# A change to a kernel

A Trainium2 kernel in raw Bass. Each change is traced through the code before it is run; then its result is given, and at the end why.

## The inputs

From the reference program:

~~~python
D_MODEL = 1024
BATCH = 1
SEQ = 1024
DEPTH = 1
N_MLSTM_HEADS = 4
MLSTM_WIDTH = D_MODEL // 2
V_HEAD_DIM = MLSTM_WIDTH // N_MLSTM_HEADS
QK_HEAD_DIM = V_HEAD_DIM // 2
QK_WIDTH = N_MLSTM_HEADS * QK_HEAD_DIM
N_GATES = 4 * N_MLSTM_HEADS
CHUNK = 128
N_FOURIER_GROUPS = 4
FOURIER_WIDTH = D_MODEL - MLSTM_WIDTH
FOURIER_GROUP_DIM = FOURIER_WIDTH // N_FOURIER_GROUPS
MIX_WIDTH = MLSTM_WIDTH + FOURIER_WIDTH
IN_SPLITS = [QK_WIDTH, QK_WIDTH, MLSTM_WIDTH, MLSTM_WIDTH, FOURIER_WIDTH, N_GATES]
IN_COLS = sum(IN_SPLITS)
D_FF = 4 * D_MODEL
N_MOD = 6
ALPHA = (2 * DEPTH) ** 0.25
BETA = (8 * DEPTH) ** -0.25
LN_EPS = 1e-5
_first_inputs = first_inputs
_narrow_inputs = first_inputs
DEPTH_2 = 2
N_HEADS = 8
QK_NOPE = 128
QK_ROPE = 64
V_HEAD = 128
Q_LORA = 384
KV_LORA = 256
ATTN_WIDTH = N_HEADS * V_HEAD
ROPE_THETA = 10000.0
Q_BLOCK = 128
CONV_WIDTH = D_MODEL
CONV_K = 31
RMS_EPS = 1e-6
N_MIXERS = 2
N_MLA = (DEPTH_2 + 1) // 2
N_CONV = DEPTH_2 // 2
HEAD_DIM = 64
def setup_inputs(seed=0):
    out = dict(first_inputs(seed))
    for name, value in second_inputs(seed + 1).items():
        if name != "x":
            out[name + "_2"] = value
    for name, value in third_inputs(seed + 2).items():
        if name != "x":
            out[name + "_3"] = value
    return out
def setup_inputs(seed=0):
    import zlib
    import numpy as np
    out = dict(_drawn_inputs(seed))
    spreads = {}
    factors = {}
    for name, (base, spread) in spreads.items():
        noise = np.random.default_rng([zlib.crc32(name.encode()), seed]).standard_normal(out[name].shape)
        drawn = base * np.exp(spread * noise) if base else spread * noise
        out[name] = __import__('jax').numpy.asarray(drawn.astype(out[name].dtype))
    for name, factor in factors.items():
        out[name] = (out[name] * factor).astype(out[name].dtype)
    return out
~~~

## The kernel

This version passes the check below. Parts that the changes do not touch are left out, as marked.

~~~python
from contextlib import ExitStack
import concourse.bass as bass
from concourse import mybir
F32 = mybir.dt.float32
I32 = mybir.dt.int32
ALU = mybir.AluOpType
ACT = mybir.ActivationFunctionType
AX = mybir.AxisListType
P = 128
SEQ = 1024
D = 1024
NT = SEQ // P
# ... lines 13 to 18 left out
class Steps:
# ... lines 20 to 25 left out
    def after(self, i, name):
        return self.sem, self.base + i * len(self.names) + (self.names.index(name) + 1)
# ... lines 28 to 59 left out
def build(nc, io, out):
    with ExitStack() as ctx:
# ... lines 62 to 79 left out
        cols = sb("cols", [P, 896])
        small = sb("small", [P, 96])
        bank = ctx.enter_context(nc.psum_tensor("bank", [P, 8, HALF], F32))
        def par(name, m=0, n=1):
            return params[:, PARAM_AT[name] + m:PARAM_AT[name] + m + n]
        eps_ln = par("eps", 0)
        eps_rms = par("eps", 1)
        weights_landed = [sem(f"weights_landed{s}") for s in range(RING)]
        products_done = sem("products_done")
        banks_free = sem("banks_free")
        params_landed = sem("params_landed")
        x_landed = [sem(f"x_landed{m}") for m in range(DT)]
        ones_ready = sem("ones_ready")
        out_written = [sem(f"out_written{n}") for n in range(2)]
        def steps(tag, names, rounds=1):
            return Steps(sem(tag), names, rounds)
        def order(first, last):
            for p in range(first, last, 2):
                for h in range(2):
                    for m in (p, p + 1):
                        yield m, h
        def count(name, m, h):
            return 2 * START[name][0] + 4 * (m // 2) + 2 * h + m % 2 + 1
        def stream(sp, name):
            t0, n, chunks = START[name]
            for m in range(n):
                t = t0 + m
                if t >= RING:
                    sp.wait_ge(products_done, MM_LEAD + 4 * ((t - RING) // 2) + 4)
                sp.dma_start(ring[:, t % RING, 0:chunks * P], io[name][m]).then_inc(weights_landed[t % RING], 16)
        def landed(eng, s, t):
            if isinstance(t, int):
                eng.wait_ge(weights_landed[s % RING], 16 * (t // RING + 1))
            else:
                eng.wait_ge(weights_landed[s % RING], (t - s) * (16 // RING) + 16 * (s // RING + 1))
        def apart(eng):
            eng.nop(nofuse=True)
        def linear(pe, name, rhs, first=0, last=None, ready=None, between=None):
            t0, n, chunks = START[name]
            for m, h in order(first, n if last is None else last):
                s = t0 + m
                if h == 0:
                    landed(pe, s, s)
                pe.wait_ge(banks_free, EV_LEAD + count(name, m, h) - 4)
                for k in range(chunks):
                    if between and (m, h, k) in between:
                        between[m, h, k]()
                    if ready and m == first:
                        pe.wait_ge(*ready(k, h))
                    mm = nc.tensor.matmul(bank[:, 2 * (m % 2) + h, :], ring[:, s % RING, k * P:(k + 1) * P],
                                          rhs(k)[:, h * HALF:(h + 1) * HALF],
                                          start=(k == 0), stop=(k == chunks - 1), skip_group_check=bool(between))
                mm.then_inc(products_done, 1)
        def take(eng, name, op, first=0, last=None, between=None):
            for m, h in order(first, START[name][1] if last is None else last):
                eng.wait_ge(products_done, MM_LEAD + count(name, m, h))
                op(bank[:, 2 * (m % 2) + h, :], m, h).then_inc(banks_free, 1)
                if between:
                    between(m, h)
        def taken(name, m=None):
            t0, n, _ = START[name]
            return banks_free, 2 * (t0 + (n if m is None else m)) + EV_LEAD
        def took(name, m, h):
            return banks_free, EV_LEAD + count(name, m, h)
        def half_of(t, m, h):
            return t[:, m, h * HALF:(h + 1) * HALF]
        def place(m, h):
            return 4 * (m // 2) + 2 * h + m % 2 + 1
        norm_kinds = {}
        def norm_steps(slot, kind, names):
            if (slot, kind) not in norm_kinds:
                norm_kinds[slot, kind] = [sem(f"norm{slot}_{kind}"), 0]
            shared = norm_kinds[slot, kind]
            made = Steps(shared[0], names, 1, shared[1])
            shared[1] += len(made.names)
            return made
        class Norm:
            def __init__(self, tag, slot, banks=(4, 6), n=DT, centred=False, affine=False, rows=False, total=False, twin=None, pairs=None, outside=False, bare=False):
                self.slot, self.banks, self.n, self.centred, self.affine = slot, banks, n, centred, affine
                self.rows, self.total, self.twin = rows, total, twin
# ... lines 160 to 165 stand in the diff
                    self.stat = norm_steps(slot, "stat", "0 1")
                    self.std = norm_steps(slot, "std", "msq0 mean0 0 msq1 mean1 1" if centred else "0 1")
                    self.small = norm_steps(slot, "small", " ".join((f"var{j} floor{j} " if centred else "") + f"rstd{j}" for j in range(2)))
                else:
                    if not outside:
                        self.squared = norm_steps(slot, "squared", " ".join(f"{m}_{h}" for m, h in pairs))
                        kinds = ("s", "q") if centred and not total else ("q",)
                        self.summed = norm_steps(slot, "summed", " ".join(f"{w}{m}_{h}" for m, h in pairs for w in kinds if m))
                    self.stat = norm_steps(slot, "stat", "0 1")
                    names = "moved{0} msq{0} var{0} floor{0} rstd{0}" if centred else "rstd{0}"
                    names = "moved{0} once{0} twice{0} rstd{0} both{0}" if twin else names
                    self.small = norm_steps(slot, "small", " ".join(names.format(j) for j in range(2)))
                    self.std = norm_steps(slot, "std", "0 1")
                    self.spread = norm_steps(slot, "spread", "0 1")
                if bare:
                    return
                self.out = norm_steps(slot, "out", " ".join((f"c{jk} " if centred else "") + f"o{jk}" for jk in halves))
                if affine:
                    self.done = norm_steps(slot, "affine", " ".join(halves))
            def col(self, what, j):
                return norm_cols[:, self.slot % 2, 16 * j + 4 * what:16 * j + 4 * what + 4]
            def ready(self, k, j):
                return self.done.after(0, f"{j}_{k}") if self.affine else self.out.after(0, f"o{j}_{k}")
            def all(self):
                return self.done.all() if self.affine else self.out.all()
        def norm_square(act, N, m, h, src, ready, scale=1.0):
            act.wait_ge(*ready)
            if m == 0:
                dst = N.sq_sum[:, h, :]
            else:
                dst = bank[:, N.banks[0] + h, :]
                if m > 1:
                    act.wait_ge(*N.summed.after(0, f"q{m - 1}_{h}"))
            nc.scalar.activation(dst, src, ACT.Square, scale=scale).then_inc(*N.squared.did(f"{m}_{h}"))
        def norm_add(v, N, m, h, src=None, src0=None, ready=None):
            if m == 0:
                return
            if src is not None:
                v.wait_ge(*ready)
                if m > 1:
                    v.wait_ge(*N.summed.after(0, f"s{m - 1}_{h}"))
                nc.vector.tensor_tensor(N.sum[:, h, :], src0 if m == 1 else N.sum[:, h, :], src, ALU.add
                                        ).then_inc(*N.summed.did(f"s{m}_{h}"))
            v.wait_ge(*N.squared.after(0, f"{m}_{h}"))
            if m > 1:
                v.wait_ge(*N.summed.after(0, f"q{m - 1}_{h}"))
            nc.vector.tensor_tensor(N.sq_sum[:, h, :], N.sq_sum[:, h, :], bank[:, N.banks[0] + h, :], ALU.add
                                    ).then_inc(*N.summed.did(f"q{m}_{h}"))
        def norm_stat(pe, N, j):
            if N is ln_conv:
                pe.wait_ge(*conv_sums.all())
            else:
                pe.wait_ge(*N.summed.after(0, f"q{N.n - 1}_{j}"))
            for what, sums in enumerate((N.sq_sum, N.sum) if N.centred else (N.sq_sum,)):
                for c in range(4):
                    mm = nc.tensor.matmul(bank[:, N.banks[0] + j, 4 * what + c:4 * what + c + 1],
                                          sums[:, j, c * P:(c + 1) * P], mean_of[:, 0:1], start=True, stop=True)
            mm.then_inc(*N.stat.did(f"{j}"))
        def norm_std(act, N, j, eps):
            if N.centred:
                act.wait_ge(*N.small.after(0, f"floor{j}"))
                src = N.col(2, j)
            elif N.twin:
                act.wait_ge(*N.small.after(0, f"twice{j}"))
                src = N.col(2, j)
            else:
                act.wait_ge(*N.stat.after(0, f"{j}"))
                src = bank[:, N.banks[0] + j, 0:4]
            nc.scalar.activation(N.col(3, j), src, ACT.Sqrt, bias=eps, scale=float(DT) / N.n).then_inc(*N.std.did(f"{j}"))
        def norm_rstd(v, N, j):
            if N.centred:
                v.wait_ge(*N.stat.after(0, f"{j}"))
                nc.vector.tensor_copy(norm_cols[:, N.slot % 2, 16 * j:16 * j + 8], bank[:, N.banks[0] + j, 0:8]
                                      ).then_inc(*N.small.did(f"moved{j}"))
                v.wait_ge(*N.small.after(0, f"moved{j}"))
                nc.vector.tensor_tensor(N.col(2, j), N.col(1, j), N.col(1, j), ALU.mult).then_inc(*N.small.did(f"msq{j}"))
                v.wait_ge(*N.small.after(0, f"msq{j}"))
                nc.vector.tensor_tensor(N.col(2, j), N.col(0, j), N.col(2, j), ALU.subtract).then_inc(*N.small.did(f"var{j}"))
                v.wait_ge(*N.small.after(0, f"var{j}"))
                nc.vector.tensor_scalar(N.col(2, j), N.col(2, j), 0.0, None, ALU.max).then_inc(*N.small.did(f"floor{j}"))
# ... lines 246 to 322 left out
        class Seven:
            def __init__(self, pairs, sums, bank0, vector):
                self.pairs, self.sums, self.bank0 = pairs, sums, bank0
                n = len(pairs)
# ... lines 327 to 332 left out
            def tile(self, j, which):
                name, pair = self.pairs[j]
# ... lines 335 to 404 left out
        if 1 in BLOCKS:
# ... lines 406 to 424 left out
            ln_out = Norm("ln_out", 0, centred=True, affine=True,
                          pairs=[(m, 0) for m in range(7)] + [(0, 1), (1, 1), (2, 1), (7, 0)] + [(m, 1) for m in range(3, 8)])
# ... lines 427 to 469 left out
            seven_ff = Seven(ff_pairs, [sums_in(X[:, 6:8, :]), kept.rearrange("p (s n) -> p s n", s=4)], 4,
                             lambda j: "c11 v w c22 c12 c21" if ff_pairs[j][0][0] == "u" else "t11 v w t22 t12 t21")
            rhs_up = in_sequence("seven_operands", "t3 t2 t1 t4")
            rhs_down = in_sequence("seven_operands", "t3 t2 t1 t4", 4 * FF_GROUPS)
            hid_restored = sem("hid_restored")
            t3_up, t2_up, t4_up = (fours(X[:, n:n + 2, :]) for n in (0, 2, 4))
            t3_down, t2_down, t4_down = (fours(B[:, n:n + 2, :]) for n in (0, 2, 4))
            down_part = B[:, 7, :].rearrange("p (n t) -> p n t", n=2)
            def last_summed(m, h):
                return taken("down3", 6) if m < 6 else took("down3", m, h)
            def up_done(g, q, n):
                return banks_free, EV_LEAD + 2 * START[f"up{g}"][0] + 4 * q + n
            gate_w = Cf[:, 0:SEQ].rearrange("p (k n) -> p k n", k=DT)
            chan_dft = kept[:, 0:2 * P]
            spectra = Hf[:, 0:4 * SEQ].rearrange("p (s g n) -> p s g n", s=4, g=4)
            folded = norm_sums.rearrange("p w j t -> p (w j) t")
            folded_in = [kept[:, 2 * P + g * HALF:2 * P + (g + 1) * HALF] if g < 2 else folded[:, g, :] for g in range(4)]
            middle = small[:, 0:4]
            def position_done(g):
                return (products_done, MM_LEAD + 2 * START["dft"][0] + 8) if g == 3 else position_dft.after(0, f"g{g}")
            R = 64
            RC = 36
            row = lambda k: Cf[0:R, k * SEQ:(k + 1) * SEQ]
            r_i, r_z, r_t, r_f, r_b, r_c, r_r, r_wi = (row(k) for k in range(8))
            r_m, r_wk, r_em = r_z, r_i, r_f
            chunked = lambda r: r.rearrange("p (c s) -> p c s", s=P)
            sel_head = kept[0:R, 0:8 * P].rearrange("p (n q) -> p n q", n=8)
            sel_pair = kept[0:R, 8 * P:12 * P].rearrange("p (n q) -> p n q", n=4)
            causal = kept[:, 12 * P:14 * P].rearrange("p (d q) -> p d q", d=2)
            token_cols = cols[:, 0:3 * NT * RC].rearrange("p (k c r) -> p k c r", k=3, c=NT)
            ends = small[0:R, 8:48].rearrange("p (k c) -> p k c", k=5)
            decays = small[:, 48:80].rearrange("p (n c) -> p n c", n=4)
            recips = small[:, 80:96].rearrange("p (k h) -> p k h", k=4)
            at = 0
            def carve(n, shape=None, **kw):
                nonlocal at
                at += n
                return Cf[:, at - n:at].rearrange(shape, **kw) if shape else Cf[:, at - n:at]
            keys_bd = carve(1024, "p (d h s) -> p d h s", d=2, h=4)
            weights_t = carve(512)
            probs_t = [norm_room[:, 512 * n:512 * n + 512] for n in range(2)]
            values = [carve(516, "p (h v) -> p h v", h=4) for _ in range(2)]
            queries = [carve(256, "p (q t) -> p q t", q=2) for _ in range(2)]
            keys_tok = [carve(512, "p (h k) -> p h k", h=4) for _ in range(2)]
            cell = carve(1032, "p (d h v) -> p d h v", d=2, h=4)
            assert at <= 5632
            sums = Hf.rearrange("p (d c n) -> p d c n", d=2, c=NT)
            head_cols = Cf[:, 5632:6144]
            head_stats = head_cols[:, 0:48].rearrange("p (b h k) -> p b h k", b=2, h=4)
            at_ripe = {c: n for n, c in enumerate(ripe)}
            head_mv = head_cols[:, 64:128].rearrange("p (n h k) -> p n h k", n=NT, h=4)
            head_std = head_cols[:, 128:160].rearrange("p (n h) -> p n h", n=NT)
            head_rstd = head_cols[:, 160:192].rearrange("p (n h) -> p n h", n=NT)
            head_bias = head_cols[:, 192:224].rearrange("p (n h) -> p n h", n=NT)
            turn_bank = {3: 4, 2: 5, 1: 6, 0: 7, 4: 4, 5: 5, 6: 6, 7: 7}
            def cell_of(n):
                i, d = n // 2, n % 2
                c = i if d == 0 else NT - 1 - i
                return i, d, c, slice(c * P, (c + 1) * P)
        def chain_tensor(pe, name, N1, N2):
            def sums(j, *tiles_):
                for k in tiles_:
                    chain_sum(pe, N2, j, k, half_of(C, k, j), half_of(X, k, j))
            pe.wait_ge(*taken(name))
            sums(0, 0, 1, 2)
            norm_stat(pe, N1, 1)
            sums(0, 3, 4)
            norm_spread(pe, N1, 1)
            sums(0, 5, 6, 7)
            sums(1, *range(DT))
        def chain_scalar(act, name, N1, N2, eps1, eps2, gain, bias, summed, gain2=None, bias2=None):
            def affine(j, *tiles_):
                for k in tiles_:
                    norm_affine(act, N1, j, k, half_of(X, k, j), gain(k), bias(k))
                    chain_square(act, N2, j, k, half_of(C, k, j), half_of(X, k, j), N1.done.after(0, f"{j}_{k}"))
            def affine2(j, *tiles_):
                if N2.affine:
                    for k in tiles_:
                        norm_affine(act, N2, j, k, half_of(H, k, j), gain2(k), bias2(k))
            for m, h in N1.pairs:
# ... lines 550 to 556 stand in the diff
            affine(0, 5, 6, 7)
            affine(1, 0, 1, 2, 3)
            chain_std(act, N2, 0, eps2)
            affine(1, 4, 5, 6, 7)
            affine2(0, 0, 1, 2, 3)
            chain_std(act, N2, 1, eps2)
            affine2(0, 4, 5, 6, 7)
            affine2(1, *range(DT))
        def chain_vector(v, name, N1, N2, evict, summed, gain2=None):
            def first(j, *tiles_):
                for k in tiles_:
                    norm_out(v, N1, j, k, half_of(X, k, j), half_of(C, k, j))
            def second(j, *tiles_):
                for k in tiles_:
                    if k == 0 and j == 0:
                        v.wait_ge(*N1.done.all())
                    norm_out(v, N2, j, k, half_of(H, k, j), half_of(X, k, j), gain2(k) if gain2 else None)
            def sum_until(m, h):
                while to_sum:
                    a, b = to_sum.pop(0)
                    norm_add(v, N1, a, b, half_of(C, a, b), half_of(C, 0, b), summed(a, b))
                    if (a, b) == (m, h):
                        break
            to_sum = list(N1.pairs)
            def between(m, h):
                evict(m, h)
                sum_until(m, h)
                if (m, h) == (6, 0) and to_sum[0][1]:
                    sum_until(2, 1)
                if (m, h) == (7, 0):
                    if to_sum[0] == (3, 1):
                        sum_until(4, 1)
                    norm_rstd(v, N1, 0)
                if (m, h) == (6, 1):
                    first(0, 0, 1)
            def rest():
                first(0, 2, 3, 4)
                norm_rstd(v, N1, 1)
                first(0, 5, 6, 7)
                first(1, 0, 1, 2, 3)
                chain_rstd(v, N2, 0)
                first(1, 4, 5, 6, 7)
                second(0, 0, 1, 2, 3)
                chain_rstd(v, N2, 1)
                second(0, 4, 5, 6, 7)
                second(1, *range(DT))
            return between, rest
        def b1_sync(sp):
            def ada(n):
                if n >= 16:
                    sp.wait_ge(*ada_dve.after(0, f"tile{n - 5}"))
                if n >= 4:
                    sp.wait_ge(ada_landed[n % 4], 16 * (n // 4))
                sp.dma_start(ada_slot(n), io["ada"][ada_order[n]]).then_inc(ada_landed[n % 4], 16)
            def proj(m):
                if m >= RING:
                    sp.wait_ge(products_done, MM_LEAD + 4 * ((m - RING) // 2) + 4)
                sp.dma_start(ring[:, m % RING, 0:DT * P], io["proj"][m]).then_inc(weights_landed[m % RING], 16)
            for n in range(12):
                ada(n)
            proj(0)
            proj(1)
            for n in range(12, 16):
                ada(n)
            for m in range(2, 16):
                proj(m)
                if m >= RING:
                    for n in range(16 + 4 * (m - RING), min(16 + 4 * (m - RING) + 4, 48)):
                        ada(n)
            for name in ["dft", "mix"] + [f"{w}{g}" for g in range(FF_GROUPS) for w in ("up", "down")]:
                stream(sp, name)
        def b1_gpsimd(pool):
            x_sum = norm_sums[:, 1].rearrange("p j t -> p (j t)")
            pool.wait_ge(x_landed[0], 16)
            for m in range(1, 4):
                pool.wait_ge(x_landed[m], 16)
                if m > 1:
                    pool.wait_ge(*x_total.after(0, f"s{m - 1}"))
                nc.gpsimd.tensor_tensor(x_sum, X[:, 0, :] if m == 1 else x_sum, X[:, m, :], ALU.add
                                        ).then_inc(*x_total.did(f"s{m}"))
# ... lines 637 to 1353 left out
        if 2 in BLOCKS:
            rms_q = Norm("rms_q", 0, banks=(4,), n=3)
            rms_kv = Norm("rms_kv", 1, banks=(6,), n=2, pairs=[(0, 0), (0, 1), (1, 0), (1, 1)])
# ... lines 1357 to 3331 left out
~~~

## The check

Each version is built for the chip and then run in the instruction-level simulator with its race detector on. The run must end, and the outputs must be finite and agree with the reference within bounds. A version can fail by a data race, a semaphore race, a deadlock, NaN or inf, wrong values, a read of memory that it has not written, or a refusal by the build. The simulator fills memory that was never written with NaN and refuses most reads of bytes that still belong to an earlier tile. The race detector takes semaphore waits and drains, with what follows from them, as order. Queue order serves between TensorE's matmuls and transposes, except in the row-tile case below; on another engine it does not order a compute instruction's write after an earlier compute instruction's read, whatever the distance. It also counts as data races, when nothing orders them, two engines on one PSUM bank and 32-partition quadrant, reads included; two matmuls from different row tiles of one tiling mode into one bank and quadrant; and two Pool instructions in which different Q7 cores both read or both write the same 16 partitions, the cores being counted from each operand's start partition. A wait on an engine's compute instruction covers its earlier compute instructions. Most reads of SBUF or PSUM bytes last written under another tensor's name are refused, padding included.

## Change 1, to the kernel above

~~~diff
--- before.py
+++ after.py
@@ -160,6 +160,7 @@
                 self.sq_sum, self.sum = norm_sums[:, slot % 2], norm_sums[:, 1]
                 pairs = pairs or [(m, h) for m, h in order(0, n + n % 2) if m < n]
                 self.pairs = pairs
+                self.std_behind = (4, 1) if (2, 1) in pairs[:pairs.index((n - 1, 0))] else (n - 1, 0)
                 halves = [f"{j}_{k}" for j in range(2) for k in range(n)]
                 if rows:
                     self.squared = norm_steps(slot, "squared", " ".join(halves))
@@ -550,7 +551,7 @@
                 if (m, h) == (7, 1):
                     affine(0, 0, 1)
                 norm_square(act, N1, m, h, half_of(C, m, h), summed(m, h))
-                if (m, h) == ((4, 1) if N1.pairs[1][0] == 1 and N1.pairs[2][0] == 2 else (7, 0)):
+                if (m, h) == N1.std_behind:
                     norm_std(act, N1, 0, eps1)
             affine(0, 2, 3, 4)
             norm_std(act, N1, 1, eps1)
~~~

### Trace

1. The diff by hunk.
   - Hunk 1, in `Norm.__init__`: adds the attribute `std_behind`, either `(4, 1)` or `(n - 1, 0)`, computed from `pairs`. It touches no buffer, bank or semaphore.
   - Hunk 2, in `chain_scalar`: the point in the ScalarE loop over `N1.pairs` where `norm_std(act, N1, 0, eps1)` is issued becomes `N1.std_behind`. It moves an ACTIVATE from bank `N.banks[0]` or `N.col(2, 0)` to `N.col(3, 0)`, together with its wait.

2. Does the new expression evaluate for each printed `Norm`? `pairs` has been filled by `pairs = pairs or [...]` two lines earlier.
   - `rms_q`, n=3: `order(0, 4)` filtered by m<3 gives (0,0),(1,0),(0,1),(1,1),(2,0),(2,1). The index of (2,0) is 4, and (2,1) is not in the first four, so the result is (2,0).
   - `rms_kv`, n=2: (1,0) is at index 2, so the result is (1,0).
   
   No ValueError arises from these. Constructors in left-out lines cannot be checked for an absent `(n - 1, 0)`.

3. Does `ln_out` keep its point? Its pairs are (0,0) to (6,0), then (0,1),(1,1),(2,1),(7,0), then (3,1) to (7,1).
   - Old test: `pairs[1][0] == 1` and `pairs[2][0] == 2` are both true, giving (4,1).
   - New test: the index of (7,0) is 10, and (2,1) sits at index 9, giving (4,1).
   
   They are identical. At (4,1), the square of (7,0) is already issued two entries earlier, so this chain is unchanged.

4. What does a norm with the default pairs and n=8 get? `order(0, 8)` yields:
   - p=0: (0,0),(1,0),(0,1),(1,1)
   - p=2: (2,0),(3,0),(2,1),(3,1)
   - p=4: (4,0),(5,0),(4,1),(5,1)
   - p=6: (6,0),(7,0),(6,1),(7,1)
   
   Old test: `pairs[2]` is (0,1), so `pairs[2][0]` is 0 and the point is (7,0). New test: (7,0) has index 13, (2,1) has index 6 and lies in the slice, so the point is (4,1), index 10. The point moves forward by three entries, ahead of the squares of (5,1), (6,0) and (7,0).

5. Can `norm_std` for half 0 finish at index 10? On a centred norm it begins `act.wait_ge(*N.small.after(0, f"floor{j}"))`.
   - `floor0` is incremented in `norm_rstd(v, N, 0)`, which first waits `N.stat.after(0, "0")`.
   - `stat` 0 is incremented by `norm_stat`, which first waits `N.summed.after(0, f"q{N.n - 1}_{j}")`, that is `q7_0`.
   - `q7_0` is produced in `norm_add` after `v.wait_ge(*N.squared.after(0, f"{m}_{h}"))`, that is `7_0`.
   - `squared` `7_0` is incremented by `norm_square(act, N1, 7, 0, ...)`, the ScalarE instruction of index 13.
   
   Index 13 stands behind the `floor0` wait of index 10 in the same instruction stream. The Trainium skill's PSUM page calls the ScalarE queue strict FIFO, so the later square cannot overtake. The loop closes: ScalarE waits on VectorE, VectorE on TensorE, TensorE on VectorE's `q7_0`, and that on ScalarE.

6. Does a non-centred norm escape? Without `twin`, `norm_std` waits `N.stat.after(0, "0")`, which needs `q7_0` again. With `twin` it waits `twice0`; its producer is left out. The plain case closes the same cycle.

7. Could an earlier count satisfy the wait, since `norm_steps` shares one semaphore per slot and kind? `Steps(shared[0], names, 1, shared[1])` gives each norm a base past the previous norm's names, and `after` returns base plus position. Earlier norms of the slot can reach only the base, so the wait needs this norm's own increments.

8. Is a default-order n=8 norm passed to `chain_scalar`? The calls are in left-out lines. The printed `chain_vector` handles two orders:
   - After (6,0), `to_sum[0][1]` is 1 for the `ln_out` order, where (0,1) is next, and 0 for the default, where (7,0) is next.
   - At (7,0), `to_sum[0] == (3, 1)` holds for `ln_out`, while the default has (6,1) next.
   
   The removed expression had the `(7, 0)` arm beside them. `BLOCKS` admits further blocks beyond the one with `ln_out`. These guards serve only a chain of the interleaved kind, so one being built is strongly indicated, though not printed.

9. Does moving the ACTIVATE create a race as well? Its waits travel inside `norm_std`, so it reads nothing early; it blocks. Bank `banks[0]` stays under the same `stat` wait. No new operand or space is involved.

10. Weighing: for `ln_out` alone the change does nothing. For a chain with default order, the wait is placed ahead of an instruction its own fulfilment needs, on every schedule, before any wrong value could be written. The forecast is a deadlock, with the remaining doubt in whether such a chain is called.

Verdict before the run: it deadlocks (chance of passing: 9 in 100).

### Result

The version deadlocked.

~~~text
DeadlockException: Deadlock detected!
simulate(): machine quiescent with 41 timeline(s) still parked — deadlock:
  Core 0: ACT waits for DVE, DVE waits for ACT.
  Core 0: ACT is stuck at I-15168 (Activation, kernel.py:235): norm0_small (Sem128) i
~~~

## Trying a fix

Step 5 found it: ACT's stuck Activation waiting on `norm0_small` (Sem128) is slot 0's `norm_std`, likely at `floor0`; DVE's wait on ACT is for square `7_0`, queued behind. The repair is to choose `(4, 1)` exactly where it comes behind `(7, 0)` in the order and `chain_vector` sums through it before `norm_rstd`.

~~~diff
--- before.py
+++ after.py
@@ -161,5 +161,5 @@
                 pairs = pairs or [(m, h) for m, h in order(0, n + n % 2) if m < n]
                 self.pairs = pairs
-                self.std_behind = (4, 1) if (2, 1) in pairs[:pairs.index((n - 1, 0))] else (n - 1, 0)
+                self.std_behind = (4, 1) if (3, 1) in pairs[pairs.index((n - 1, 0)) + 1:][:1] else (n - 1, 0)
                 halves = [f"{j}_{k}" for j in range(2) for k in range(n)]
                 if rows:
~~~

For `ln_out`, `(3, 1)` directly follows `(7, 0)`, so its point stays `(4, 1)`. In the default order `(6, 1)` follows, so the point returns to `(7, 0)`, behind the square that the wait needs. The test mirrors `to_sum[0] == (3, 1)` in `chain_vector`. No count or space changes; only a left-out pair order with another dependence remains a small risk. Chance of passing: 96 in 100.

The patched version passed the check.

The run confirms that the patched version ends and agrees with the reference; it was not run on a chip. The patch cures the fault, keeps `std_behind`, and gives up only the early point, which cannot work in the default order: for both traced orders the point is the one before the change.

The cause's "DVE's wait on ACT is for square `7_0`" is false for the default order: VectorE sums `(5, 1)` earlier, so it would stop first at square `5_1`. No run shows which square it was.

## Why change 1 failed

The rule comes from the code: a wait may not precede, in one stream, an instruction that its fulfilment needs. Before the change, `pairs[2]`, which is (0,1) in the default order, kept `norm_std` behind the (7,0) square.

In the default order the first square that VectorE lacks is (5,1): `norm_add` waits `N.squared.after(0, "5_1")`, whose increment stands behind the blocked ACTIVATE.

A chip would hang too: these are real semaphore waits, and the Trainium skill's PSUM page calls the ScalarE queue strict FIFO.

The trace in hindsight. Steps 4 and 5 decided it; the indices 6, 10 and 13 recount correctly.

Step 5 gives a true dependency chain but not the likely reported one: VectorE should stop earlier, at `squared` `5_1`, and TensorE does not appear in the message.

Step 8 is false in "These guards serve only a chain of the interleaved kind": both conditions are true for the `ln_out` order and false for the default one. The sound inference is that such tests would be needless if every chain used the `ln_out` order. Its claim that a default chain is built rested on left-out calls; the deadlock and the pass of the patched version, which changes only the placing test, bear out that a chain is built whose point the change had moved, and of the printed orders only the default one with n=8 fits. The message names only the semaphore, but the code settles `floor0`: `chain_vector` gives `norm_add` a source, so `norm_add` looks up names such as `s1_0` in `N.summed`, and these exist only for a centred norm. The cases of step 6 therefore cannot occur as the first norm of this chain.

To carry over. When a condition that places a waiting instruction in a shared loop is rewritten, evaluate it for every order the loop can receive, and check that everything the wait needs from the same engine is issued before that place.
